# Modulated transformer layer with two gated attention branches and squared-ReLU MLP

A Trainium2 kernel in Tile, and a series of changes to it. Each change is traced through the code, then its result is given.

The kernel runs one transformer layer on 640 token columns: modulation and RMS norm, two attention mixers, gated projections, and an MLP in four chunks. TensorE multiplies operands split into a high and a low float32r part, ScalarE does the copies and exponentials, VectorE does the reductions and residuals, and DMA queues load weights through the `st` ring. In `attention`, each unit's scores `S`, transposes `T` and delayed `pv` are interleaved with steps of `fill_tile`, paced by `STEP` and limited by `allowed`. SBUF tiles come from tagged rings (`u`, `k`, `V`, `r`, `h`, `o`), and the eight PSUM banks from tags `g`, `s`, `t` and `o`. Tile derives the waits from tile accesses, and under `manual_schedule` each engine keeps the written order.

## The inputs

The reference program's inputs, by name, type and shape:

~~~text
x_prompt: float32 [1, 128, 1024]
x_sample: float32 [1, 512, 1024]
cache_a_k: float32 [1, 1, 128, 2, 64]
cache_a_v: float32 [1, 1, 128, 2, 64]
cache_b_k: float32 [1, 1, 128, 8, 64]
cache_b_v: float32 [1, 1, 128, 8, 64]
c: float32 [1, 1024]
c_ctx: float32 [1024]
w_mod: float32 [1, 1024, 6144]
b_mod: float32 [1, 6144]
norm1_g: float32 [1, 1024]
norm2_g: float32 [1, 1024]
w_in: float32 [1, 1024, 4352]
q_norm_g: float32 [1, 64]
k_norm_g: float32 [1, 64]
nat_bias: float32 [1, 8, 15, 31]
w_br_a: float32 [1, 512, 1024]
w_br_b: float32 [1, 512, 1024]
w_out: float32 [1, 1024, 1024]
w_mlp_in: float32 [1, 1024, 4096]
w_mlp_out: float32 [1, 4096, 1024]
final_norm_g: float32 [1024]
~~~

## The kernel

This version passes the check below.

~~~python
import math
from contextlib import ExitStack
import numpy as np
import concourse.bass as bass
import concourse.tile as tile
from concourse import mybir
from concourse._compat import with_exitstack
F32 = mybir.dt.float32
F32R = mybir.dt.float32r
AF = mybir.ActivationFunctionType
OP = mybir.AluOpType
AX = mybir.AxisListType
P = 128
NT = 640
HT = 320
KT = 8
EPS = 1e-6
FIRST = (4, 5, 0)
AFILL = (1, 10, 2, 6, 3, 14)
BFILL = (11, 7, 15, 12, 8, 16, 13, 9, 17)
NR = 9
STEP = 1900
MANUAL = True
NG = 1
NBIAS = 1280
HALVES = (slice(0, HT), slice(HT, NT))
@with_exitstack
def trunk_layer(ctx: ExitStack, tc: tile.TileContext, xT, cT, cRow, wmodA, wmodB, bmod, gains, qkg, tabs, consts,
                cacheK, cacheV, bias, w_in, w_br, w_out, w1, w2, yT, akT, avT, bkT, bvT):
    nc = tc.nc
    PE, ACT, DVE = nc.tensor, nc.scalar, nc.vector
    if MANUAL:
        ctx.enter_context(tc.manual_schedule())
    cst = ctx.enter_context(tc.tile_pool(name="cst", bufs=1))
    sp = ctx.enter_context(tc.tile_pool(name="sp", bufs=1))
    wp = ctx.enter_context(tc.tile_pool(name="wp", bufs=1))
    hp_ = ctx.enter_context(tc.tile_pool(name="hp", bufs=1))
    pp = ctx.enter_context(tc.tile_pool(name="pp", bufs=1, space=bass.MemoryType.PSUM))
    phase = ExitStack()
    ctx.callback(phase.close)
    cur = {}
    def open_phase(name, nu):
        phase.close()
        cur["p"] = phase.enter_context(tc.tile_pool(name=name, bufs=1, reuse_waits="tile"))
        cur["nu"] = nu
        return cur["p"]
    def u(name, dt=F32):
        return cur["p"].tile([P, NT], dt, tag="u", bufs=cur["nu"], name=name)
    def u512(name, dt=F32, bufs=6):
        return cur["p"].tile([P, 512], dt, tag="r", bufs=bufs, name=name)
    def h_pair(name):
        return tuple(hp_.tile([P, NT], F32R, tag="h", bufs=16, name=name + x) for x in "hl")
    def o_tile(name, dt=F32):
        return hp_.tile([P, NT], dt, tag="o", bufs=9, name=name)
    def v_tile(name):
        return cur["p"].tile([P, NT], F32R, tag="v", bufs=26, name=name)
    def small(name, n=2, bufs=24):
        return sp.tile([P, n], F32, tag=f"s{n}", bufs=bufs, name=name)
    def ps_g():
        return pp.tile([P, 512], F32, tag="g", bufs=NG, name="pg")
    def ps_s():
        return pp.tile([P, 2, 512], F32, tag="s", bufs=2, name="pss")
    def ps_t():
        return pp.tile([P, 512], F32, tag="t", bufs=3 - NG, name="pt")
    def ps_o():
        return pp.tile([P, 512], F32, tag="o", bufs=1, name="po")
    def r32(ap):
        return ap.bitcast(F32)
    ACT.preload_act_table_set("natural_log_exp_and_others")
    p0 = open_phase("p0", 13)
    cc = cst.tile([P, KT, 2], F32, name="cc")
    nc.sync.dma_start(cc, cT)
    con = cst.tile([P, 2 * P + 2], F32, name="con")
    nc.sync.dma_start(con, consts)
    ident, blk, sel = con[:, 0:P], con[:, P:2 * P], con[0:4, 2 * P:2 * P + 2]
    gn = cst.tile([P, 3, KT], F32, name="gn")
    nc.sync.dma_start(gn, gains)
    bm = cst.tile([P, 48], F32, name="bm")
    nc.sync.dma_start(bm, bmod)
    qk_g = cst.tile([P, 2], F32, name="qk_g")
    nc.sync.dma_start(qk_g, qkg)
    ones = cst.tile([P, P], F32, name="ones")
    DVE.memset(ones, 1.0 / 1024.0)
    eps = cst.tile([P, 1], F32, name="eps")
    DVE.memset(eps, EPS)
    xs = []
    for f in range(KT):
        x = u(f"x{f}")
        nc.sync.dma_start(x, xT[:, f, :])
        xs.append(x)
    sc_e = cst.tile([P, KT, 2], F32, name="sc_e")
    ACT.activation(sc_e, cc, AF.Exp, scale=-1.0)
    DVE.tensor_scalar(sc_e, sc_e, 1.0, None, op0=OP.add)
    DVE.reciprocal(sc_e, sc_e)
    DVE.tensor_mul(sc_e, sc_e, cc)
    cst4 = cst.tile([P, KT, 4], F32R, name="cst4")
    ACT.activation(cst4[:, :, 0:2], sc_e, AF.Copy)
    DVE.tensor_sub(cst4[:, :, 2:4], sc_e, r32(cst4[:, :, 0:2]))
    b1 = cst.tile([P, 48], F32, name="b1")
    DVE.tensor_scalar(b1, bm, 1.0, None, op0=OP.add)
    def sq_add(acc, x, f, sl):
        if f == 0:
            ACT.activation(acc[:, sl], x[:, sl], AF.Square)
        else:
            q = u("sq")
            ACT.activation(q[:, sl], x[:, sl], AF.Square)
            DVE.tensor_add(acc[:, sl], acc[:, sl], q[:, sl])
    def rstd_half(acc, rstd, h):
        sl = HALVES[h]
        p = ps_t()
        PE.matmul(p[:, :HT], ones, acc[:, sl], start=True, stop=True)
        ACT.activation(rstd[:, sl], p[:, :HT], AF.Ln, bias=eps)
        ACT.activation(rstd[:, sl], rstd[:, sl], AF.Exp, scale=-0.5)
    acc = u("acc")
    rstd = u("rstd")
    for f in range(KT):
        sq_add(acc, xs[f], f, slice(0, NT))
    for h in range(2):
        rstd_half(acc, rstd, h)
    def w_order():
        for n in FIRST + AFILL:
            yield ("in", n), w_in[n]
        for n in BFILL:
            yield ("in", n), w_in[n]
        for n in range(KT):
            for key, src in ((("in", 18 + n), w_in[18 + n]), (("in", 26 + n), w_in[26 + n]), (("br", n), w_br[n])):
                if key[0] == "br" or key[1] not in BFILL:
                    yield key, src
        for n in range(KT):
            yield ("out", n), w_out[n]
        for c in range(4):
            for n in range(KT):
                yield ("w1", 8 * c + n), w1[8 * c + n]
            for n in range(KT):
                yield ("w2", 8 * c + n), w2[c, n]
    class Weights:
        def __init__(self):
            self.order = list(w_order())
            self.pos = {k: i for i, (k, _) in enumerate(self.order)}
            self.st, self.t = {}, {}
            self.nd = self.nc = self.live = 0
        def dma(self):
            if self.nd < len(self.order):
                st = wp.tile([P, KT, P], F32, tag="st", bufs=2, name="wst")
                nc.sync.dma_start(st, self.order[self.nd][1].rearrange("p (k n) -> p k n", k=KT))
                self.st[self.nd] = st
            self.nd += 1
        def conv(self):
            while self.nd <= min(self.nc + 1, len(self.order) - 1):
                self.dma()
            st = self.st.pop(self.nc)
            hi = wp.tile([P, KT, P], F32R, tag="wh", bufs=3, name="wh")
            lo = wp.tile([P, KT, P], F32R, tag="wl", bufs=3, name="wl")
            ACT.activation(hi, st, AF.Copy)
            DVE.tensor_sub(lo, st, r32(hi))
            self.t[self.nc] = (hi, lo)
            self.nc += 1
            self.live += 1
        def get(self, *key):
            i = self.pos[key]
            while self.nc <= i:
                self.conv()
            return self.t.pop(i)
        def done(self):
            self.live -= 1
            self.ahead()
        def ahead(self):
            if self.live < 3 and self.nc < len(self.order):
                self.conv()
    W = Weights()
    def gemm_k(ps, w, x, h, k, xk, first, last):
        wh, wl = w
        xh, xl = x[xk]
        sl = HALVES[h]
        PE.matmul(ps, wh[:, k], xh[:, sl], start=first, stop=False)
        PE.matmul(ps, wh[:, k], xl[:, sl], start=False, stop=False)
        PE.matmul(ps, wl[:, k], xh[:, sl], start=False, stop=last)
    def gemm(ps, w, x, h, ks=range(KT)):
        ks = list(ks)
        for i, k in enumerate(ks):
            gemm_k(ps, w, x, h, k, i if len(ks) < KT else k, i == 0, i == len(ks) - 1)
    def split(dst, src, sl=slice(None)):
        ACT.activation(dst[0][:, sl], src[:, sl], AF.Copy)
        DVE.tensor_sub(dst[1][:, sl], src[:, sl], r32(dst[0][:, sl]))
    SEGS = {0: ((slice(0, P), 0), (slice(P, HT), 1)), 1: ((slice(HT, NT), 1),)}
    def modulate(dst, xn, s, sh, h):
        hf = u("hf")
        for sl, g in SEGS[h]:
            ACT.activation(dst[0][:, sl], xn[:, sl], AF.Identity, scale=s[:, g:g + 1], bias=sh[:, g:g + 1])
            DVE.tensor_scalar(hf[:, sl], xn[:, sl], s[:, g:g + 1], sh[:, g:g + 1], op0=OP.mult, op1=OP.add)
        sl = HALVES[h]
        DVE.tensor_sub(dst[1][:, sl], hf[:, sl], r32(dst[0][:, sl]))
    W0 = [W.get("in", n) for n in FIRST]
    pa, pb = ps_s(), ps_s()
    g0, g1_ = ps_g(), ps_t()
    acc0 = [(pa[:, 0, :HT], pa[:, 1, :HT]), (pb[:, 0, :HT], pb[:, 1, :HT]), (g0[:, :HT], g1_[:, :HT])]
    H1 = []
    for f in range(KT):
        pm = ps_o()
        for q in range(4):
            st = p0.tile([P, 512], F32, tag="ms", bufs=6, name="ms")
            nc.sync.dma_start(st, wmodA[f, :, q * 512:(q + 1) * 512])
            mh = p0.tile([P, 512], F32R, tag="mh", bufs=5, name="mh")
            ml = p0.tile([P, 512], F32R, tag="ml", bufs=5, name="ml")
            ACT.activation(mh, st, AF.Copy)
            DVE.tensor_sub(ml, st, r32(mh))
            for kk in range(2):
                k = 2 * q + kk
                for w in (mh, ml):
                    PE.matmul(pm[0:4, :256], cst4[:, k], w[:, kk * 256:(kk + 1) * 256],
                              start=(k == 0 and w is mh), stop=(k == 7 and w is ml))
        mrow = p0.tile([4, 256], F32, tag="mrow", bufs=2, name="mrow")
        ACT.activation(mrow, pm[0:4, :256], AF.Copy)
        pt = ps_t()
        PE.matmul(pt[:, 0:2], mrow[:, 0:P], sel, start=True, stop=True)
        PE.matmul(pt[:, 2:4], mrow[:, P:2 * P], sel, start=True, stop=True)
        sh, s = small("sh1"), small("sc1")
        DVE.tensor_scalar(sh, pt[:, 0:2], bm[:, f:f + 1], None, op0=OP.add)
        DVE.tensor_scalar(s, pt[:, 2:4], b1[:, 8 + f:9 + f], gn[:, 0, f:f + 1], op0=OP.add, op1=OP.mult)
        xn = u("xn")
        DVE.tensor_mul(xn, xs[f], rstd)
        hp = h_pair(f"h{f}")
        for h in range(2):
            modulate(hp, xn, s, sh, h)
        H1.append(hp)
        for i in range(3):
            for h in range(2):
                gemm_k(acc0[i][h], W0[i], H1, h, f, f, f == 0, f == KT - 1)
    kp = open_phase("attn", 20)
    cos, sin = u512("cos", bufs=NR), u512("sin", bufs=NR)
    nc.sync.dma_start(cos, tabs[0])
    nc.sync.dma_start(sin, tabs[1])
    ck, cv = u("ck"), u("cv")
    nc.sync.dma_start(ck, cacheK)
    nc.sync.dma_start(cv, cacheV)
    SHUF = [(i + 16) % 32 for i in range(32)]
    def r_(name, dt=F32):
        return u512(name, dt, NR)
    def kt_tile(name):
        return kp.tile([P, 896], F32R, tag="k", bufs=8, name=name)
    def qk_norm(raw, g, h):
        sl = HALVES[h]
        sq = r_("qsq")
        ACT.activation(sq[:, :HT], raw[:, sl], AF.Square)
        pt = ps_t()
        PE.matmul(pt[:, :HT], blk, sq[:, :HT], start=True, stop=True)
        rs = r_("qrs")
        ACT.activation(rs[:, :HT], pt[:, :HT], AF.Ln, bias=eps)
        ACT.activation(rs[:, :HT], rs[:, :HT], AF.Exp, scale=-0.5)
        DVE.scalar_tensor_tensor(raw[:, sl], raw[:, sl], g, rs[:, :HT], op0=OP.mult, op1=OP.mult)
    def rope(raw):
        lat = raw[:, P:NT]
        rot, t = r_("rot"), r_("rt")
        DVE.stream_shuffle(rot, lat, SHUF)
        DVE.tensor_mul(rot, rot, sin)
        DVE.tensor_mul(t, lat, cos)
        DVE.tensor_add(lat, t, rot)
    def half(e):
        return slice(64 * e, 64 * e + 64)
    def q_part(qs, e, sl, src):
        ACT.activation(qs[half(e), sl], src[half(e)], AF.Copy, scale=0.125)
        DVE.scalar_tensor_tensor(qs[half(1 - e), sl], src[half(e)], 0.125, r32(qs[half(e), sl]),
                                 op0=OP.mult, op1=OP.subtract)
    def k_part(k, e, dst, src):
        s = src[half(e)]
        ACT.activation(k[0][half(e), dst], s, AF.Copy)
        DVE.tensor_sub(k[1][half(e), dst], s, r32(k[0][half(e), dst]))
    def k_dup(k, e, n):
        for t in k:
            nc.sync.dma_start(r32(t[half(1 - e), :n]), r32(t[half(e), :n]))
    def v_cols(v, t0, n):
        vv = v[:, t0 * 256:(t0 + n) * 256].rearrange("p (a b) -> p a b", b=P)
        return vv[:, :, 0:64], vv[:, :, 64:P]
    def v_stack(raw, cvp):
        v = kp.tile([P, 6 * 256], F32R, tag="V", bufs=2, name="vst")
        for t0, n in ((5, 1), (0, 4), (4, 1)):
            if t0 == 5:
                s = cvp
            else:
                s = ps_t()
                for j in range(n):
                    PE.transpose(s[:, j * P:(j + 1) * P], raw[:, (t0 + j) * P:(t0 + j + 1) * P], ident)
                s = s[:, :n * P]
            s = s.rearrange("p (a d) -> p a d", d=64)
            vh, vl = v_cols(v, t0, n)
            ACT.activation(vh, s, AF.Copy)
            DVE.tensor_sub(vl, s, r32(vh))
        return lambda t, e: v[:, t * 256 + e * P:t * 256 + (e + 1) * P]
    def p_split(pt, n):
        ph, pl = r_("ph", F32R), r_("pl", F32R)
        ACT.activation(ph[:, :n], pt[:, :n], AF.Copy)
        DVE.tensor_sub(pl[:, :n], pt[:, :n], r32(ph[:, :n]))
        return ph, pl
    def combine(dst, ps, n):
        t = r_("ct")
        ACT.activation(t[0:64, :n], ps[64:P], AF.Copy)
        DVE.tensor_add(dst, ps[0:64], t[0:64, :n])
    def normalise(p, sm):
        rc = small("rc", 1)
        DVE.reciprocal(rc, sm)
        DVE.tensor_scalar(p, p, rc, None, op0=OP.mult)
    class HeadA:
        nS, nT = 4, 5
        def __init__(self, hd):
            self.j, self.e, self.g = hd // 2, hd % 2, hd // 4
            self.need = ("aq", self.j)
        def S(self, qt):
            if qt == 0:
                self.p = []
            q = AQ[self.j][self.e][:, P + qt * P:P + (qt + 1) * P]
            kh, kl = AK[self.g]
            ps = ps_s()
            for j in range(2):
                c = slice(P + j * HT, P + (j + 1) * HT)
                PE.matmul(ps[:, j, :HT], q, kh[:, c], start=True, stop=False)
                PE.matmul(ps[:, j, :HT], q, kl[:, c], start=False, stop=True)
            p = u("pa")
            nm, sm = small("nm", 1), small("sm", 1)
            DVE.tensor_reduce(nm, ps[:, :, :HT], axis=AX.XY, op=OP.max, negate=True)
            ACT.activation(p.rearrange("p (a b) -> p a b", a=2), ps[:, :, :HT], AF.Exp, bias=nm, accum_out=sm)
            normalise(p, sm)
            self.p.append(p)
            return 540
        def T(self, t):
            pt = ps_t()
            for qt in range(4):
                PE.transpose(pt[:, qt * P:(qt + 1) * P], self.p[qt][:, t * P:(t + 1) * P], ident)
            ph, pl = p_split(pt, 512)
            def pv():
                if t == 0:
                    self.po = ps_o()
                v = AV(t + 1, self.g)
                PE.matmul(self.po, v, ph, start=(t == 0), stop=False)
                PE.matmul(self.po, v, pl, start=False, stop=(t == 4))
                if t == 4:
                    combine(AO[self.j][half(self.e), P:NT], self.po, 512)
                return 430
            return 250, pv
    BQ = ((P, 384, 1, 256), (P, 512, 0, 0), (384, 512, 0, 128), (512, 384, 1, 0))
    BL = (0, 0, 1, 2)
    BG = (((4, 0, 4),), ((0, 0, 2), (3, 2, 4)), ((1, 0, 3),), ((2, 1, 4),))
    class HeadB:
        nS, nT = 4, 4
        def __init__(self, hd):
            self.hd, self.j, self.e = hd, hd // 2, hd % 2
            self.need = ("b", self.j)
        def S(self, qt):
            if qt == 0:
                self.p = []
                self.bt = [u("bt") for _ in range(2)]
                for i in range(2):
                    nc.sync.dma_start(self.bt[i], bias[self.hd, :, i * NT:(i + 1) * NT])
            if qt % 2 == 0:
                self.ps = ps_s()
            ps = self.ps[:, qt % 2]
            kh, kl = BK[self.j][self.e]
            c0, w, bi, b0 = BQ[qt]
            q = BQS[self.j][self.e][:, P + qt * P:P + (qt + 1) * P]
            PE.matmul(ps[:, :w], q, kh[:, c0:c0 + w], start=True, stop=False)
            PE.matmul(ps[:, :w], q, kl[:, c0:c0 + w], start=False, stop=True)
            p = u("pb")
            mx, nm, sm = small("mx", 1), small("nm", 1), small("sm", 1)
            DVE.tensor_tensor_reduce(ps[:, :w], ps[:, :w], self.bt[bi][:, b0:b0 + w], 1.0, -3.0e38,
                                     OP.add, OP.max, accum_out=mx)
            DVE.tensor_scalar(nm, mx, -1.0, None, op0=OP.mult)
            ACT.activation(p[:, :w], ps[:, :w], AF.Exp, bias=nm, accum_out=sm)
            normalise(p[:, :w], sm)
            self.p.append(p)
            return 380
        def T(self, gi):
            pt = ps_t()
            c = 0
            for t, q0, q1 in BG[gi]:
                for qt in range(q0, q1):
                    k = (0, 0, 384, 256)[qt] if t == 4 else (P if qt < 2 else 0) + (t - BL[qt]) * P
                    PE.transpose(pt[:, c:c + P], self.p[qt][:, k:k + P], ident)
                    c += P
            ph, pl = p_split(pt, c)
            def pv():
                if gi == 0:
                    self.po = ps_o()
                c = 0
                for t, q0, q1 in BG[gi]:
                    n = (q1 - q0) * P
                    v = BV[self.j](5 if t == 4 else t + 1, self.e)
                    PE.matmul(self.po[:, q0 * P:q1 * P], v, ph[:, c:c + n], start=(gi == 0), stop=False)
                    PE.matmul(self.po[:, q0 * P:q1 * P], v, pl[:, c:c + n], start=False, stop=(gi == 3))
                    c += n
                if gi == 3:
                    combine(BO[self.j][half(self.e), P:NT], self.po, 512)
                return 400
            return 230, pv
    class CtxPair:
        nS, nT = 1, 1
        def __init__(self, mixer, j):
            self.mixer, self.j = mixer, j
            self.need = ("aq" if mixer == "a" else "b", j)
        def S(self, _):
            j = self.j
            if self.mixer == "a":
                qs, ks = AQ[j], (AK[j // 2],) * 2
            else:
                qs, ks = BQS[j], BK[j]
            ps = ps_s()
            for e in range(2):
                for i in range(2):
                    PE.matmul(ps[:, e, 0:256], qs[e][:, 0:P], ks[e][i][:, 0:256], start=(i == 0), stop=(i == 1))
            self.p = p = r_("pc")
            nm, sm, rc = small("cm"), small("cs"), small("cr")
            DVE.tensor_reduce(nm, ps[:, :, 0:P], axis=AX.X, op=OP.max, negate=True)
            for e in range(2):
                ACT.activation(p[:, e * P:(e + 1) * P], ps[:, e, 0:P], AF.Exp, bias=nm[:, e:e + 1],
                               accum_out=sm[:, e:e + 1])
            DVE.reciprocal(rc, sm)
            for e in range(2):
                DVE.tensor_scalar(p[:, e * P:(e + 1) * P], p[:, e * P:(e + 1) * P], rc[:, e:e + 1], None, op0=OP.mult)
            return 430
        def T(self, _):
            pt = ps_t()
            for e in range(2):
                PE.transpose(pt[:, e * P:(e + 1) * P], self.p[:, e * P:(e + 1) * P], ident)
            ph, pl = p_split(pt, 256)
            def pv():
                for e in range(1 if self.mixer == "a" else 2):
                    v, o = (AV(0, self.j // 2), AO) if self.mixer == "a" else (BV[self.j](0, e), BO)
                    po = ps_o()
                    PE.matmul(po[:, :256], v, ph[:, :256], start=True, stop=False)
                    PE.matmul(po[:, :256], v, pl[:, :256], start=False, stop=True)
                    for e2 in (0, 1) if self.mixer == "a" else (e,):
                        combine(o[self.j][half(e2), 0:P], po[:, e2 * P:(e2 + 1) * P], P)
                return 430
            return 110, pv
    AQ, BQS, BK, BV = {}, {}, {}, {}
    AO = [None] * 4
    BO = [None] * 4
    ready = set()
    def a_q_post(j, raw):
        for h in range(2):
            qk_norm(raw, qk_g[:, 0:1], h)
        rope(raw)
        AQ[j] = [u("qs", F32R) for _ in range(2)]
        for e in range(2):
            q_part(AQ[j][e], e, slice(0, NT), raw)
        ready.add(("aq", j))
    raws = []
    for i in range(3):
        raw = u("raw")
        for h in range(2):
            if h:
                DVE.tensor_copy(raw[:, HALVES[h]], acc0[i][h])
            else:
                ACT.activation(raw[:, HALVES[h]], acc0[i][h], AF.Copy)
        raws.append(raw)
    for _ in range(3):
        W.done()
    for h in range(2):
        qk_norm(raws[0], qk_g[:, 1:2], h)
    nc.sync.dma_start(akT, raws[0][:, 0:P])
    rope(raws[0])
    AK = []
    for e in range(2):
        k = (kt_tile("akh"), kt_tile("akl"))
        k_part(k, e, slice(NT, NT + P), ck[:, 0:P])
        k_part(k, e, slice(0, NT), raws[0])
        k_dup(k, e, NT + P)
        AK.append(k)
    a_q_post(0, raws[2])
    nc.sync.dma_start(avT, raws[1][:, 0:P])
    AV = v_stack(raws[1], cv[:, 0:P])
    def fill_tile(n):
        w = W.get("in", n)
        kind, j = ("aq", n) if n < 4 else ("bq", n - 6) if n < 10 else ("bk", n - 10) if n < 14 else ("bv", n - 14)
        raw = qs = ks = None
        for h in range(2):
            sl = HALVES[h]
            pg = ps_g()
            ps = pg[:, :HT]
            for k in range(KT):
                gemm_k(ps, w, H1, h, k, k, k == 0, k == KT - 1)
                yield 400
            if h == 1:
                W.done()
            if kind == "bq":
                if h == 0:
                    qs = [u("qs", F32R) for _ in range(2)]
                for e in range(2):
                    q_part(qs[e], e, sl, ps)
            else:
                if h == 0:
                    raw = u("raw")
                ACT.activation(raw[:, sl], ps, AF.Copy)
        if kind == "aq":
            a_q_post(j, raw)
        elif kind == "bq":
            BQS[j] = qs
        elif kind == "bk":
            nc.sync.dma_start(bkT[j], raw[:, 0:P])
            ckj = ck[:, (j + 1) * P:(j + 2) * P]
            BK[j] = []
            for e in range(2):
                k = (kt_tile("bkh"), kt_tile("bkl"))
                k_part(k, e, slice(P, 2 * P), ckj)
                k_part(k, e, slice(6 * P, 7 * P), ckj)
                k_part(k, e, slice(0, P), raw[:, 0:P])
                k_part(k, e, slice(2 * P, 6 * P), raw[:, P:NT])
                k_dup(k, e, 7 * P)
                BK[j].append(k)
        else:
            nc.sync.dma_start(bvT[j], raw[:, 0:P])
            BV[j] = v_stack(raw, cv[:, (j + 1) * P:(j + 2) * P])
            ready.add(("b", j))
    class Filler:
        def __init__(self):
            self.todo = list(AFILL + BFILL)
            self.allowed = len(AFILL)
            self.cur = None
            self.debt = 0
        def step(self):
            while True:
                if self.cur is None:
                    if not self.todo or not self.allowed:
                        return None
                    self.allowed -= 1
                    self.cur = fill_tile(self.todo.pop(0))
                c = next(self.cur, None)
                if c is not None:
                    return c
                self.cur = None
        def spend(self, ns):
            self.debt += ns
            while self.debt > 0:
                c = self.step()
                if c is None:
                    self.debt = 0
                    return
                self.debt -= c
        def until(self, what):
            while what not in ready and self.step() is not None:
                pass
            assert what in ready, what
    F = Filler()
    def attention(units):
        prev = pend = None
        for cur_u in units + [None]:
            if cur_u is not None:
                F.until(cur_u.need)
                if AO[cur_u.j] is None and not isinstance(cur_u, HeadB) and getattr(cur_u, "mixer", "a") == "a":
                    AO[cur_u.j] = o_tile(f"ao{cur_u.j}")
                elif isinstance(cur_u, HeadB) and BO[cur_u.j] is None:
                    BO[cur_u.j] = o_tile(f"bo{cur_u.j}")
                    F.allowed += 3
            steps = max(cur_u.nS if cur_u else 0, prev.nT if prev else 0)
            for i in range(steps):
                t, new = 0, None
                if prev is not None and i < prev.nT:
                    c, new = prev.T(i)
                    t += c
                if cur_u is not None and i < cur_u.nS:
                    t += cur_u.S(i)
                if pend is not None:
                    t += pend()
                pend = new
                F.spend(max(0, STEP - t))
            prev = cur_u
        if pend is not None:
            pend()
    units = []
    for j in range(4):
        units += [HeadA(2 * j), HeadA(2 * j + 1), CtxPair("a", j)]
    for j in range(4):
        units += [HeadB(2 * j), HeadB(2 * j + 1), CtxPair("b", j)]
    attention(units)
    mp = open_phase("late", 9)
    mods = cst.tile([P, 32, 2], F32, name="mods")
    def late_mods():
        cb = mp.tile([P, 2, 1024], F32, name="cb")
        for i in range(2):
            nc.sync.dma_start(cb[:, i], bass.AP(tensor=cRow.tensor, offset=cRow.offset + i * 1024,
                                                ap=[[0, P], [1, 1024]]))
            for q in range(2):
                c = cb[:, i, q * 512:(q + 1) * 512]
                t = mp.tile([P, 512], F32, tag="mt", bufs=1, name="cbt")
                ACT.activation(t, c, AF.Exp, scale=-1.0)
                ACT.activation(t, t, AF.Ln, bias=1.0)
                ACT.activation(t, t, AF.Exp, scale=-1.0)
                DVE.tensor_mul(c, c, t)
        for n in range(32):
            part = small("mp", 4, 4)
            for q in range(2):
                st = mp.tile([P, 512], F32, tag="ms", bufs=2, name="wmt")
                nc.sync.dma_start(st, wmodB[n, :, q * 512:(q + 1) * 512])
                for i in range(2):
                    t = mp.tile([P, 512], F32, tag="mt", bufs=1, name="mt")
                    DVE.scalar_tensor_tensor(t, st, 1.0, cb[:, i, q * 512:(q + 1) * 512], op0=OP.mult, op1=OP.mult,
                                             accum_out=part[:, 2 * q + i:2 * q + i + 1])
            DVE.tensor_add(mods[:, n], part[:, 0:2], part[:, 2:4])
            if 16 <= n < 24:
                DVE.tensor_scalar(mods[:, n], mods[:, n], b1[:, 16 + n:17 + n], gn[:, 1, n - 16:n - 15],
                                  op0=OP.add, op1=OP.mult)
            else:
                DVE.tensor_scalar(mods[:, n], mods[:, n], bm[:, 16 + n:17 + n], None, op0=OP.add)
            yield
    lm = late_mods()
    def mod(chunk, f):
        return mods[:, 8 * chunk + f]
    def sigmoid(ps):
        s = u("sg")
        ACT.activation(s[:, :HT], ps, AF.Exp, scale=-1.0)
        ACT.activation(s[:, :HT], s[:, :HT], AF.Ln, bias=1.0)
        ACT.activation(s[:, :HT], s[:, :HT], AF.Exp, scale=-1.0)
        return s
    class Units:
        n = 0
        def ps(self):
            self.n += 1
            if self.n % 3:
                if self.n % 3 == 1:
                    self.s = ps_s()
                return self.s[:, self.n % 3 - 1, :HT]
            return ps_g()[:, :HT]
    un = Units()
    AOS, BOS = [], []
    for j in range(4):
        for src, dst in ((AO[j], AOS), (BO[j], BOS)):
            d = (v_tile("osh"), o_tile("osl", F32R))
            split(d, src)
            dst.append(d)
    M = []
    for n in range(KT):
        wa, wb, wr = W.get("in", 18 + n), W.get("in", 26 + n), W.get("br", n)
        m = (v_tile("mh"), v_tile("ml"))
        sg = {}
        for i, w in enumerate((wa, wb)):
            for h in range(2):
                ps = un.ps()
                gemm(ps, w, H1, h)
                sg[i, h] = sigmoid(ps)
            W.done()
        for h in range(2):
            sl = HALVES[h]
            for i, src in enumerate((AOS, BOS)):
                ps = un.ps()
                gemm(ps, wr, src, h, range(4 * i, 4 * i + 4))
                DVE.tensor_mul(sg[i, h][:, :HT], ps, sg[i, h][:, :HT])
            DVE.tensor_add(sg[0, h][:, :HT], sg[0, h][:, :HT], sg[1, h][:, :HT])
            ACT.activation(m[0][:, sl], sg[0, h][:, :HT], AF.Copy)
            DVE.tensor_sub(m[1][:, sl], sg[0, h][:, :HT], r32(m[0][:, sl]))
        W.done()
        M.append(m)
        for _ in range(3):
            next(lm)
    def order(n, tail):
        a = [(i, h) for i in range(n - tail) for h in range(2)]
        return a + [(i, h) for h in range(2) for i in range(n - tail, n)]
    X1 = {}
    acc2 = u("acc2")
    Wt = {}
    for n, h in order(KT, 3):
        if n not in Wt:
            Wt[n] = W.get("out", n)
            X1[n] = o_tile(f"x1_{n}")
            nc.sync.dma_start(X1[n], xT[:, n, :])
        ps = un.ps()
        gemm(ps, Wt[n], M, h)
        if h:
            W.done()
        off = HALVES[h].start
        for sl, g in SEGS[h]:
            DVE.scalar_tensor_tensor(X1[n][:, sl], ps[:, sl.start - off:sl.stop - off], mod(0, n)[:, g:g + 1],
                                     X1[n][:, sl], op0=OP.mult, op1=OP.add)
        sq_add(acc2, X1[n], n, HALVES[h])
    rstd2 = u("rstd2")
    H2 = [h_pair(f"hh{f}") for f in range(KT)]
    for h in range(2):
        rstd_half(acc2, rstd2, h)
        for f in range(KT):
            xn = u("xn2")
            DVE.tensor_mul(xn[:, HALVES[h]], X1[f][:, HALVES[h]], rstd2[:, HALVES[h]])
            modulate(H2[f], xn, mod(2, f), mod(1, f), h)
    acc3 = u("acc3")
    for c in range(4):
        hid = [(v_tile("hidh"), v_tile("hidl")) for _ in range(KT)]
        Wt = {}
        units = [(i, h) for i in range(KT) for h in range(2)]
        if c == 0:
            units = [(i, h) for h in range(2) for i in range(3)] + units[6:]
        for n, h in units:
            if n not in Wt:
                Wt[n] = W.get("w1", 8 * c + n)
            ps = un.ps()
            gemm(ps, Wt[n], H2, h)
            if h:
                W.done()
            sl = HALVES[h]
            r = u("rl")
            ACT.activation(r[:, :HT], ps, AF.Relu)
            ACT.activation(hid[n][0][:, sl], r[:, :HT], AF.Square)
            DVE.tensor_mul(r[:, :HT], r[:, :HT], r[:, :HT])
            DVE.tensor_sub(hid[n][1][:, sl], r[:, :HT], r32(hid[n][0][:, sl]))
            if c == 0 and h == 0:
                next(lm)
        Wt = {}
        for n, h in order(KT, 3 if c == 3 else 0):
            if n not in Wt:
                Wt[n] = W.get("w2", 8 * c + n)
            ps = un.ps()
            gemm(ps, Wt[n], hid, h)
            if h:
                W.done()
            off = HALVES[h].start
            for sl, g in SEGS[h]:
                DVE.scalar_tensor_tensor(X1[n][:, sl], ps[:, sl.start - off:sl.stop - off], mod(3, n)[:, g:g + 1],
                                         X1[n][:, sl], op0=OP.mult, op1=OP.add)
            if c == 3:
                sq_add(acc3, X1[n], n, HALVES[h])
    rstd3 = u("rstd3")
    for h in range(2):
        rstd_half(acc3, rstd3, h)
        for f in range(KT):
            sl = HALVES[h]
            y = u("y")
            DVE.scalar_tensor_tensor(y[:, sl], X1[f][:, sl], gn[:, 2, f:f + 1], rstd3[:, sl], op0=OP.mult, op1=OP.mult)
            nc.sync.dma_start(yT[:, f, sl], y[:, sl])
def _tiles(w, n0, n1):
    K = w.shape[0]
    w = w[:, n0:n1].reshape(K // P, P, (n1 - n0) // P, P)
    return np.ascontiguousarray(w.transpose(2, 1, 0, 3)).reshape((n1 - n0) // P, P, K)
def _rope_tables():
    t = np.arange(512)
    col, row = t // 8, t % 8
    inv = (10000.0 ** (-np.arange(16, dtype=np.float64) / 16))
    ang = np.zeros((P, 512))
    sgn = np.zeros((P, 1))
    for p in range(P):
        d = p % 64
        ang[p] = (row if d < 32 else col) * inv[d % 16]
        sgn[p] = -1.0 if d % 32 < 16 else 1.0
    return np.stack([np.cos(ang), np.sin(ang) * sgn]).astype(np.float32)
def _bias_index():
    MASK, ZERO = 15 * 31, 15 * 31 + 1
    def block(qc0, kc0, kcn):
        q, k = np.arange(P)[:, None], np.arange(kcn * 8)[None, :]
        cq, rq = qc0 + q // 8, q % 8
        ck, rk = kc0 + k // 8, k % 8
        cs = np.clip(cq - 8, 0, 48)
        ok = (ck >= cs) & (ck < cs + 16)
        idx = (rk - rq + 7) * 31 + np.clip(ck - cq + 15, 0, 30)
        return np.where(ok, idx, MASK)
    z = np.full((P, P), ZERO)
    return np.concatenate([z, block(16, 0, 48), z, block(48, 32, 32), z, block(0, 0, 32)], axis=1)
def _host(i):
    a = {k: np.asarray(v) for k, v in i.items()}
    f = np.float32
    x = np.concatenate([a["x_prompt"][0], a["x_sample"][0].reshape(8, 64, 1024).transpose(1, 0, 2).reshape(512, 1024)])
    feat = lambda t: np.ascontiguousarray(t.T.reshape(KT, P, -1).transpose(1, 0, 2))
    cvec = np.stack([a["c_ctx"], a["c"][0]])
    wm = a["w_mod"][0]
    sh = _tiles(wm, 0, 1024).reshape(8, P, 8, P)
    sc = _tiles(wm, 1024, 2048).reshape(8, P, 8, P)
    wmodA = np.concatenate([sh, sc], axis=3).reshape(8, P, 2048)
    wmodB = np.ascontiguousarray(wm[:, 2048:].T).reshape(32, P, 1024)
    col = lambda v: np.ascontiguousarray(v.reshape(-1, P).T)
    gains = np.stack([col(a["norm1_g"][0]), col(a["norm2_g"][0]), col(a["final_norm_g"])], axis=1)
    qkg = np.stack([np.tile(a["q_norm_g"][0], 2), np.tile(a["k_norm_g"][0], 2)], axis=1)
    con = np.zeros((P, 2 * P + 2), f)
    con[:, 0:P] = np.eye(P)
    con[0:64, P:P + 64] = 1.0 / 64
    con[64:P, P + 64:2 * P] = 1.0 / 64
    for r in range(4):
        con[r, 2 * P + r % 2] = 1.0
    keys = np.concatenate([a["cache_a_k"][0, 0].reshape(P, P), a["cache_b_k"][0, 0].reshape(P, 512)], axis=1)
    cacheK = np.ascontiguousarray(keys.T.reshape(5, P, P).transpose(1, 0, 2)).reshape(P, NT)
    cacheV = np.concatenate([a["cache_a_v"][0, 0].reshape(P, P), a["cache_b_v"][0, 0].reshape(P, 512)], axis=1)
    nb = a["nat_bias"][0].reshape(8, 15 * 31)
    nb = np.concatenate([nb, np.tile(np.array([[-1e30, 0.0]], f), (8, 1))], axis=1)
    bias = nb[:, _bias_index()]
    wbr = np.concatenate([_tiles(a["w_br_a"][0], 0, 1024), _tiles(a["w_br_b"][0], 0, 1024)], axis=2)
    w2 = a["w_mlp_out"][0].reshape(4, 1024, 1024)
    arrays = dict(
        xT=feat(x), cT=feat(cvec), cRow=cvec, wmodA=wmodA, wmodB=wmodB, bmod=col(a["b_mod"][0]), gains=gains, qkg=qkg,
        tabs=_rope_tables(), consts=con, cacheK=cacheK, cacheV=cacheV, bias=bias,
        w_in=_tiles(a["w_in"][0], 0, 4352), w_br=wbr, w_out=_tiles(a["w_out"][0], 0, 1024),
        w1=_tiles(a["w_mlp_in"][0], 0, 4096), w2=np.stack([_tiles(w2[c], 0, 1024) for c in range(4)]),
    )
    return {k: np.ascontiguousarray(v) for k, v in arrays.items()}
_OUTS = dict(yT=(P, KT, NT), akT=(P, P), avT=(P, P), bkT=(4, P, P), bvT=(4, P, P))
def kernel(**inputs):
    import concourse.bacc as _bacc
    from concourse.bass_utils import run_bass_kernel_spmd as _run
    nc = _bacc.Bacc("TRN2", target_bir_lowering=False, num_devices=1)
    arrays = _host(inputs)
    args = [nc.dram_tensor(k, v.shape, mybir.dt.from_np(v.dtype), kind="ExternalInput").ap() for k, v in arrays.items()]
    args += [nc.dram_tensor(k, s, F32, kind="ExternalOutput").ap() for k, s in _OUTS.items()]
    with tile.TileContext(nc) as tc:
        trunk_layer(tc, *args)
    r = _run(nc, [arrays], core_ids=[0])
    o = {k: np.asarray(r.results[0][k]) for k in _OUTS}
    y = o["yT"].transpose(2, 1, 0).reshape(NT, 1024)
    yp = np.ascontiguousarray(y[:P])[None]
    ys = np.ascontiguousarray(y[P:].reshape(64, 8, 1024).transpose(1, 0, 2)).reshape(1, 512, 1024)
    ak = np.ascontiguousarray(o["akT"].T).reshape(1, 1, P, 2, 64)
    av = np.ascontiguousarray(o["avT"].T).reshape(1, 1, P, 2, 64)
    bk = np.ascontiguousarray(o["bkT"].transpose(2, 0, 1)).reshape(1, 1, P, 8, 64)
    bv = np.ascontiguousarray(o["bvT"].transpose(2, 0, 1)).reshape(1, 1, P, 8, 64)
    return yp, ys, ak, av, bk, bv
~~~

## The check

Each version is built for the chip and then run in the instruction-level simulator with its race detector on. The run must end, and the outputs must be finite and agree with the reference within bounds. A version can fail by a data race (a PSUM bank conflict among them), a semaphore race, a deadlock, NaN or inf, wrong values, a read of memory that it has not written, or a refusal by the build. The simulator fills memory that was never written with NaN and refuses most reads of bytes that still belong to an earlier tile. Tile gives a tile its slot at its first write; tiles of one tag take their slots in the order in which the code first writes them, while other ready work may be reordered; a deadlock over slots is found when the kernel is built.

## Change 1, to the kernel above

~~~diff
--- before.py
+++ after.py
@@ -19,9 +19,9 @@
 AFILL = (1, 10, 2, 6, 3, 14)
 BFILL = (11, 7, 15, 12, 8, 16, 13, 9, 17)
 NR = 9
-STEP = 1900
-MANUAL = True
-NG = 1
+STEP = 1300
+MANUAL = False
+NG = 2
 NBIAS = 1280
 HALVES = (slice(0, HT), slice(HT, NT))
 @with_exitstack
~~~

The change sets `MANUAL` to False, `STEP` to 1300 and `NG` to 2, which gives tag `g` two PSUM slots and tag `t` one. Two things are to be checked: whether each `pt` of the `wmodA` loop can get a `t` slot while `g1_` accumulates, and whether the `u` slots of phase `attn` still free in first-write order under the new filler pacing.

`g1_` comes from `ps_t()` and is the accumulator `acc0[2][1]`. Its first write is the last `gemm_k` of trip `f = 0`, and its last reader is the copy into `raws[2]` after trip `f = 7`. `bufs=3 - NG` is now 1. In trip 0 `pt` takes that slot, and the two `DVE.tensor_scalar` lines for `sh` and `s` read it and free it. Then `g1_` takes it.

In trip 1 `PE.matmul(pt[:, 0:2], mrow[:, 0:P], sel, start=True, stop=True)` needs a `t` slot: one slot, held by `g1_`. `g1_` must still receive the products of `H1[1]` to `H1[7]`. `modulate` builds `H1[1]` from `sh` and `s`, which read this `pt`. So `pt` waits on `g1_`, `g1_` on `H1[1]`, and `H1[1]` on `pt`. The first is a slot wait and the other two are data dependences; no reordering removes them.

`STEP` is read only by `F.spend(max(0, STEP - t))`, whose first units use `AK` and `AQ[0]`, built from `acc0`. The filler pacing in `attn` is never reached; the build stops in the `wmodA` loop.

Verdict: it deadlocks.

Result: the version deadlocked.

~~~text
DeadlockException: Deadlock detected!
Tile wh_849 (needed by I-851, InstActivation from kernel.py::154) is waiting for a slot of tag 'wh' (without tag= or offset=, a tile's tag is its name) of pool 'wp' (bufs=3); all of that tag's slots are held by wh_150, wh_156, wh_162.
Tile pt_295 (needed by I-296, InstMatmult from kernel.py::215) is waiting for a slot of tag 't' of pool 'pp' (bufs=1); all of that tag's slots are held by pt_169.
Tile po_498 (needed by I-505, InstMatmult from kernel.py::210) is waiting for a slot of tag 'o' of pool 'pp' (bufs=1); all of that tag's slots are held by po_416.
Tile mrow_457 (needed by I-458, InstActivation from kernel.py::213) is waiting for a slot of tag 'mrow' (without tag= or offset=, a tile's tag is its name) of pool 'p0' (bufs=2); all of that tag's slots are held by mrow_293, mrow_375.
[cut]
~~~

## Change 2, to the kernel above

~~~diff
--- before.py
+++ after.py
@@ -20,8 +20,7 @@
 BFILL = (11, 7, 15, 12, 8, 16, 13, 9, 17)
 NR = 9
 STEP = 1900
-MANUAL = True
-NG = 1
+MANUAL = False
 NBIAS = 1280
 HALVES = (slice(0, HT), slice(HT, NT))
 @with_exitstack
@@ -29,6 +28,7 @@
                 cacheK, cacheV, bias, w_in, w_br, w_out, w1, w2, yT, akT, avT, bkT, bvT):
     nc = tc.nc
     PE, ACT, DVE = nc.tensor, nc.scalar, nc.vector
+    MISC = nc.gpsimd
     if MANUAL:
         ctx.enter_context(tc.manual_schedule())
     cst = ctx.enter_context(tc.tile_pool(name="cst", bufs=1))
@@ -57,11 +57,11 @@
     def small(name, n=2, bufs=24):
         return sp.tile([P, n], F32, tag=f"s{n}", bufs=bufs, name=name)
     def ps_g():
-        return pp.tile([P, 512], F32, tag="g", bufs=NG, name="pg")
+        return pp.tile([P, 512], F32, tag="g", bufs=2, name="pg")
     def ps_s():
-        return pp.tile([P, 2, 512], F32, tag="s", bufs=2, name="pss")
+        return pp.tile([P, 512], F32, tag="s", bufs=3, name="pss")
     def ps_t():
-        return pp.tile([P, 512], F32, tag="t", bufs=3 - NG, name="pt")
+        return pp.tile([P, 512], F32, tag="t", bufs=2, name="pt")
     def ps_o():
         return pp.tile([P, 512], F32, tag="o", bufs=1, name="po")
     def r32(ap):
@@ -191,9 +191,8 @@
         sl = HALVES[h]
         DVE.tensor_sub(dst[1][:, sl], hf[:, sl], r32(dst[0][:, sl]))
     W0 = [W.get("in", n) for n in FIRST]
-    pa, pb = ps_s(), ps_s()
-    g0, g1_ = ps_g(), ps_t()
-    acc0 = [(pa[:, 0, :HT], pa[:, 1, :HT]), (pb[:, 0, :HT], pb[:, 1, :HT]), (g0[:, :HT], g1_[:, :HT])]
+    b0 = [f() for f in (ps_s, ps_s, ps_s, ps_g, ps_g, ps_t)]
+    acc0 = [(b0[2 * i][:, :HT], b0[2 * i + 1][:, :HT]) for i in range(3)]
     H1 = []
     for f in range(KT):
         pm = ps_o()
@@ -267,7 +266,7 @@
         DVE.tensor_sub(k[1][half(e), dst], s, r32(k[0][half(e), dst]))
     def k_dup(k, e, n):
         for t in k:
-            nc.sync.dma_start(r32(t[half(1 - e), :n]), r32(t[half(e), :n]))
+            MISC.dma_start(r32(t[half(1 - e), :n]), r32(t[half(e), :n]))
     def v_cols(v, t0, n):
         vv = v[:, t0 * 256:(t0 + n) * 256].rearrange("p (a b) -> p a b", b=P)
         return vv[:, :, 0:64], vv[:, :, 64:P]
@@ -309,15 +308,18 @@
                 self.p = []
             q = AQ[self.j][self.e][:, P + qt * P:P + (qt + 1) * P]
             kh, kl = AK[self.g]
-            ps = ps_s()
+            ps = [ps_s(), ps_s()]
+            p = u("pa")
+            n2, s2, nm, sm = small("n2"), small("s2"), small("nm", 1), small("sm", 1)
             for j in range(2):
                 c = slice(P + j * HT, P + (j + 1) * HT)
-                PE.matmul(ps[:, j, :HT], q, kh[:, c], start=True, stop=False)
-                PE.matmul(ps[:, j, :HT], q, kl[:, c], start=False, stop=True)
-            p = u("pa")
-            nm, sm = small("nm", 1), small("sm", 1)
-            DVE.tensor_reduce(nm, ps[:, :, :HT], axis=AX.XY, op=OP.max, negate=True)
-            ACT.activation(p.rearrange("p (a b) -> p a b", a=2), ps[:, :, :HT], AF.Exp, bias=nm, accum_out=sm)
+                PE.matmul(ps[j][:, :HT], q, kh[:, c], start=True, stop=False)
+                PE.matmul(ps[j][:, :HT], q, kl[:, c], start=False, stop=True)
+                DVE.tensor_reduce(n2[:, j:j + 1], ps[j][:, :HT], axis=AX.X, op=OP.max, negate=True)
+            DVE.tensor_tensor(nm, n2[:, 0:1], n2[:, 1:2], op=OP.min)
+            for j in range(2):
+                ACT.activation(p[:, HALVES[j]], ps[j][:, :HT], AF.Exp, bias=nm, accum_out=s2[:, j:j + 1])
+            DVE.tensor_add(sm, s2[:, 0:1], s2[:, 1:2])
             normalise(p, sm)
             self.p.append(p)
             return 540
@@ -344,15 +346,14 @@
         def __init__(self, hd):
             self.hd, self.j, self.e = hd, hd // 2, hd % 2
             self.need = ("b", self.j)
+        def prefetch(self):
+            self.bt = [u("bt") for _ in range(2)]
+            for i in range(2):
+                MISC.dma_start(self.bt[i], bias[self.hd, :, i * NT:(i + 1) * NT])
         def S(self, qt):
             if qt == 0:
                 self.p = []
-                self.bt = [u("bt") for _ in range(2)]
-                for i in range(2):
-                    nc.sync.dma_start(self.bt[i], bias[self.hd, :, i * NT:(i + 1) * NT])
-            if qt % 2 == 0:
-                self.ps = ps_s()
-            ps = self.ps[:, qt % 2]
+            ps = ps_s()
             kh, kl = BK[self.j][self.e]
             c0, w, bi, b0 = BQ[qt]
             q = BQS[self.j][self.e][:, P + qt * P:P + (qt + 1) * P]
@@ -401,10 +402,10 @@
                 qs, ks = AQ[j], (AK[j // 2],) * 2
             else:
                 qs, ks = BQS[j], BK[j]
-            ps = ps_s()
+            ps = ps_s().rearrange("p (a b) -> p a b", a=2)
             for e in range(2):
                 for i in range(2):
-                    PE.matmul(ps[:, e, 0:256], qs[e][:, 0:P], ks[e][i][:, 0:256], start=(i == 0), stop=(i == 1))
+                    PE.matmul(ps[:, e], qs[e][:, 0:P], ks[e][i][:, 0:256], start=(i == 0), stop=(i == 1))
             self.p = p = r_("pc")
             nm, sm, rc = small("cm"), small("cs"), small("cr")
             DVE.tensor_reduce(nm, ps[:, :, 0:P], axis=AX.X, op=OP.max, negate=True)
@@ -455,7 +456,7 @@
         W.done()
     for h in range(2):
         qk_norm(raws[0], qk_g[:, 1:2], h)
-    nc.sync.dma_start(akT, raws[0][:, 0:P])
+    MISC.dma_start(akT, raws[0][:, 0:P])
     rope(raws[0])
     AK = []
     for e in range(2):
@@ -465,7 +466,7 @@
         k_dup(k, e, NT + P)
         AK.append(k)
     a_q_post(0, raws[2])
-    nc.sync.dma_start(avT, raws[1][:, 0:P])
+    MISC.dma_start(avT, raws[1][:, 0:P])
     AV = v_stack(raws[1], cv[:, 0:P])
     def fill_tile(n):
         w = W.get("in", n)
@@ -549,6 +550,11 @@
                 elif isinstance(cur_u, HeadB) and BO[cur_u.j] is None:
                     BO[cur_u.j] = o_tile(f"bo{cur_u.j}")
                     F.allowed += 3
+                nxt = [x for x in units[units.index(cur_u) + 1:] if isinstance(x, HeadB)][:1]
+                if isinstance(cur_u, (HeadB, CtxPair)) and nxt and not hasattr(nxt[0], "bt"):
+                    nxt[0].prefetch()
+                if isinstance(cur_u, HeadB) and not hasattr(cur_u, "bt"):
+                    cur_u.prefetch()
             steps = max(cur_u.nS if cur_u else 0, prev.nT if prev else 0)
             for i in range(steps):
                 t, new = 0, None
@@ -613,11 +619,7 @@
         n = 0
         def ps(self):
             self.n += 1
-            if self.n % 3:
-                if self.n % 3 == 1:
-                    self.s = ps_s()
-                return self.s[:, self.n % 3 - 1, :HT]
-            return ps_g()[:, :HT]
+            return (ps_g if self.n % 5 < 2 else ps_s)()[:, :HT]
     un = Units()
     AOS, BOS = [], []
     for j in range(4):
~~~

The change leaves scheduling to Tile, makes every `ps_s` tile one bank, splits the `HeadA` softmax by halves, prefetches `bt`, and moves several DMAs to `nc.gpsimd`. Two things are to be checked: whether the 20 `u` slots of `attn` suffice with prefetched `bt` held across units, and whether `n2`, `s2`, `nm` and `sm` give the same row maximum and sum.

`CtxPair("a", 0)` already prefetches the `bt` pair of `HeadB(0)`, so two slots stay taken through the A heads. A fill costs 16 yields of 400, and the spends put the `raw` of fill 14 in `HeadA(5)`. Live there: `ck`, `cv`, two `bt`, eight `pa`, the pairs `AQ[2]`, `AQ[3]` and `BQS[0]`, and that `raw`, 2 + 2 + 8 + 6 + 1 = 19. In the B heads `ck`, `cv`, eight `pb`, four `bt` and two `qs` pairs make at most 18. Each first write finds one of 20 slots freed by lines written earlier, so the earliest unissued instruction never lacks a `u` slot, whatever Tile moves; `allowed` still keeps the `k` and `V` fills behind the readers of the slots they take. PSUM holds 2 + 3 + 2 + 1 = 8 banks, and `HeadA.S` takes two of the three `s` slots and reads both in the same call.

`n2[:, j:j + 1]` is the negated maximum of 320 key columns. `OP.min` of -m0 and -m1 is -max(m0, m1), so `nm` is the negated maximum over all 640. Both Exp calls use that `nm`, write disjoint `HALVES[j]` of `p`, and put their sums in separate columns of `s2`; `sm` adds the two. `normalise` divides by the full row sum.

Verdict: it passes the check.

Result: the version passed the check.

## Change 3, to the kernel above

~~~diff
--- before.py
+++ after.py
@@ -20,7 +20,6 @@
 BFILL = (11, 7, 15, 12, 8, 16, 13, 9, 17)
 NR = 9
 STEP = 1900
-MANUAL = True
 NG = 1
 NBIAS = 1280
 HALVES = (slice(0, HT), slice(HT, NT))
@@ -29,8 +28,6 @@
                 cacheK, cacheV, bias, w_in, w_br, w_out, w1, w2, yT, akT, avT, bkT, bvT):
     nc = tc.nc
     PE, ACT, DVE = nc.tensor, nc.scalar, nc.vector
-    if MANUAL:
-        ctx.enter_context(tc.manual_schedule())
     cst = ctx.enter_context(tc.tile_pool(name="cst", bufs=1))
     sp = ctx.enter_context(tc.tile_pool(name="sp", bufs=1))
     wp = ctx.enter_context(tc.tile_pool(name="wp", bufs=1))
@@ -511,32 +508,19 @@
             ready.add(("b", j))
     class Filler:
         def __init__(self):
-            self.todo = list(AFILL + BFILL)
-            self.allowed = len(AFILL)
-            self.cur = None
+            self.g = (c for n in AFILL + BFILL for c in fill_tile(n))
             self.debt = 0
-        def step(self):
-            while True:
-                if self.cur is None:
-                    if not self.todo or not self.allowed:
-                        return None
-                    self.allowed -= 1
-                    self.cur = fill_tile(self.todo.pop(0))
-                c = next(self.cur, None)
-                if c is not None:
-                    return c
-                self.cur = None
         def spend(self, ns):
             self.debt += ns
             while self.debt > 0:
-                c = self.step()
+                c = next(self.g, None)
                 if c is None:
-                    self.debt = 0
                     return
                 self.debt -= c
         def until(self, what):
-            while what not in ready and self.step() is not None:
-                pass
+            while what not in ready:
+                if next(self.g, None) is None:
+                    break
             assert what in ready, what
     F = Filler()
     def attention(units):
@@ -548,7 +532,6 @@
                     AO[cur_u.j] = o_tile(f"ao{cur_u.j}")
                 elif isinstance(cur_u, HeadB) and BO[cur_u.j] is None:
                     BO[cur_u.j] = o_tile(f"bo{cur_u.j}")
-                    F.allowed += 3
             steps = max(cur_u.nS if cur_u else 0, prev.nT if prev else 0)
             for i in range(steps):
                 t, new = 0, None
~~~

The change drops `manual_schedule` and replaces the `Filler`'s `allowed` count with one generator running through `AFILL + BFILL`. Two things are to be checked: whether every reader of `AK`, `AV`, `BK` and `BV` is emitted before a fill tile reuses its `k` or `V` slot, and whether `u` slots taken by early fill tiles free without waiting on later first writes.

Without `allowed` the generator runs on into `BFILL`. Seven fills cost 44800 and the spends reach 44500 after `CtxPair("a", 2)`, so fill 11's `k_part` is written in `HeadA(6)`, while `AK[1]` has readers up to `CtxPair("a", 3).S`. Those matmuls need nothing of fill 11, so Tile runs them and `k` frees. `V` has two slots, `AV` and `BV[0]`. Nine fills cost 57600, passed in step 3 of `CtxPair("a", 3)`: fill 15's `v_stack` is written before `HeadA(7).T(4)`.

The first write of `v` waits for `AV`. The transposes for `t0` 0 and 4 do not touch `v`; they take both `t` slots, and their readers write into `v`. `T(4)`'s `pt` is next in first-write order. `AV` frees only after the `pv` of `t == 4`, fed by that `pt`. So `v` waits on `AV`, `AV` on `pv`, `pv` on `pt`, and `pt` on two slots held for `v`.

The `u` tiles start no circle: `ck`, `cv`, eight `pa`, three `qs` pairs and fill 11's `raw`, held while its `k_part` lines wait, make 17 of 20 in `HeadA(7)`.

Verdict: it deadlocks.

Result: the version deadlocked.

~~~text
DeadlockException: Deadlock detected!
Tile vst_2626 (needed by I-2627, InstActivation from kernel.py::283) is waiting for a slot of tag 'V' of pool 'attn' (bufs=2); all of that tag's slots are held by vst_2085, vst_933.
Tile pt_2644 (needed by I-2645, InstMatmult from kernel.py::324) is waiting for a slot of tag 't' of pool 'pp' (bufs=2); all of that tag's slots are held by pt_2629, pt_2636.
Tile bkh_3388 (needed by I-3390, InstActivation from kernel.py::263) is waiting for a slot of tag 'k' of pool 'attn' (bufs=8); all of that tag's slots are held by bkh_2259, bkh_2271, bkh_2787, bkh_2799, bkl_2260, bkl_2272, bkl_2788, bkl_2800.
Tile pss_3131 (needed by I-3132, InstMatmult from kernel.py::356) is waiting for a slot of tag 's' of pool 'pp' (bufs=2); all of that tag's slots are held by pss_2958, pss_3068.
[cut]
~~~

## Change 4, on top of change 2

~~~diff
--- before.py
+++ after.py
@@ -20,7 +20,8 @@
 BFILL = (11, 7, 15, 12, 8, 16, 13, 9, 17)
 NR = 9
 STEP = 1900
-MANUAL = False
+MANUAL = True
+NG = 1
 NBIAS = 1280
 HALVES = (slice(0, HT), slice(HT, NT))
 @with_exitstack
@@ -495,7 +496,7 @@
         elif kind == "bq":
             BQS[j] = qs
         elif kind == "bk":
-            nc.sync.dma_start(bkT[j], raw[:, 0:P])
+            MISC.dma_start(bkT[j], raw[:, 0:P])
             ckj = ck[:, (j + 1) * P:(j + 2) * P]
             BK[j] = []
             for e in range(2):
@@ -507,7 +508,7 @@
                 k_dup(k, e, 7 * P)
                 BK[j].append(k)
         else:
-            nc.sync.dma_start(bvT[j], raw[:, 0:P])
+            MISC.dma_start(bvT[j], raw[:, 0:P])
             BV[j] = v_stack(raw, cv[:, (j + 1) * P:(j + 2) * P])
             ready.add(("b", j))
     class Filler:
~~~

The change turns `manual_schedule` on, defines `NG` again and issues the `bkT` and `bvT` stores from `nc.gpsimd`. Two things are to be checked: whether `bt` loads waiting for `u` slots on the gpsimd queue never precede a store or `k_dup` copy they depend on, and whether each engine's written order lets the `s`, `g`, `t` and `o` slots free.

The `bt` pair of `HeadB(0)` is written on gpsimd at the start of `CtxPair("a", 0)`. Live `u` tiles then: `ck`, `cv`, `AQ[0]`, `AQ[1]`, four `pa`, and fill 10's `raw`, 11 in all, so the pair makes 13 of 20. At the start of `HeadB(1)`, for `HeadB(2)`, they are `ck`, `cv`, two `bt`, four `pb`, `BQS[0]` and fill 11's `raw`, again 11. Every other slot belongs to a tile whose last access is written above the load, stores and `k_dup` copies included. The peak is 19, in `HeadA(5)`. No `bt` load waits on a transfer behind it.

`HeadA.S` takes two of three `s` slots and reads both in the same call; `HeadB` and `CtxPair` take one. In the `wmodA` loop `b0[5]` holds one `t` slot and `pt` the other; later each `pt` is read before the next is written. After the `raws` copies until the late phase only fills use `g`, one at a time. `po` opens at a unit's first `pv` and ends in `combine` before the next opens. Every wait points to an earlier written line, so each engine's order proceeds.

Verdict: it passes the check.

Result: the version passed the check.

## Change 5, to the kernel above

~~~diff
--- before.py
+++ after.py
@@ -29,8 +29,6 @@
                 cacheK, cacheV, bias, w_in, w_br, w_out, w1, w2, yT, akT, avT, bkT, bvT):
     nc = tc.nc
     PE, ACT, DVE = nc.tensor, nc.scalar, nc.vector
-    if MANUAL:
-        ctx.enter_context(tc.manual_schedule())
     cst = ctx.enter_context(tc.tile_pool(name="cst", bufs=1))
     sp = ctx.enter_context(tc.tile_pool(name="sp", bufs=1))
     wp = ctx.enter_context(tc.tile_pool(name="wp", bufs=1))
~~~

The change removes the two lines that enter `tc.manual_schedule()`, so Tile orders the instructions while `MANUAL` stays defined but unread. Two things are to be checked: whether `u` slots in `attn` can be granted in first-write order however ready work is reordered, and whether `bt` and weight loads sharing `nc.sync` never wait on slots whose release needs a DMA queued behind them.

The largest `u` count is in `HeadA(5)`, where fill 14's `raw` is written: `ck`, `cv`, eight `pa`, the pairs `AQ[2]`, `AQ[3]` and `BQS[0]`, and that `raw`, 2 + 8 + 6 + 1 = 17. In the B heads `ck`, `cv`, eight `pb`, two `bt` and two `qs` pairs make at most 16. With 20 slots granted in first-write order, a first write that is the earliest unissued instruction always finds a slot, because every tile before it without a later access has finished. Moving other ready work forward cannot take that slot.

`conv` issues the load of index `nc + 1` before converting index `nc`. The `st` slot it takes is that of index `nc - 1`, read by the `ACT.activation(hi, st, AF.Copy)` and `DVE.tensor_sub(lo, st, r32(hi))` of the previous `conv`. After the three tiles of `FIRST` only `ahead` converts, while `self.live < 3`, so at most three `wh` and three `wl` tiles are live. The `bt` pair, written in `S(0)`, stays within the 16 counted above, and the `bkT` and `bvT` stores that release a `raw` are written at the end of its own fill. Each load on `nc.sync` waits only on lines written before it.

Verdict: it passes the check.

Result: the version passed the check.
